# A change to a kernel

A Trainium2 kernel in raw Bass. Each change is traced through the code before it is run; then its result is given, and at the end why.

## The inputs

From the reference program:

~~~python
D_MODEL = 1024
BATCH = 1
SEQ = 512
DEPTH = 2
CHUNK = 64
Q_BLOCK = 128
ROPE_THETA = 10000.0
NORM_EPS = 1e-6
A_HEADS = 4
A_QK_DIM = 64
A_V_DIM = 2 * A_QK_DIM
B_HEADS = 8
B_Q_RANK = 256
B_KV_RANK = 128
B_NOPE_DIM = 64
B_ROPE_DIM = 32
B_V_DIM = 64
C_HEADS = 16
C_HEAD_DIM = 64
C_WIDTH = C_HEADS * C_HEAD_DIM
A_Q_COLS = A_HEADS * 2 * A_QK_DIM
A_V_COLS = A_HEADS * A_V_DIM
AB_IN_SPLITS = (A_Q_COLS, A_Q_COLS, A_V_COLS, B_Q_RANK, B_KV_RANK, B_ROPE_DIM)
AB_IN_DIM = sum(AB_IN_SPLITS)
AB_OUT_DIM = A_HEADS * A_V_DIM + B_HEADS * B_V_DIM
D_FF = ((8 * D_MODEL // 3 + 255) // 256) * 256
N_EVEN = (DEPTH + 1) // 2
N_ODD = DEPTH // 2
kernel_name = "hybrid_diff_mla_stickbreak_trunk"
_drawn_inputs = setup_inputs
def setup_inputs(seed: int = 0) -> dict:
    key = jax.random.key(seed)
    keys = list(jax.random.split(key, 32))
    def dense(shape, fan_in):
        return jax.random.normal(keys.pop(), shape, jnp.float32) * fan_in ** -0.5
    def gain(shape):
        return 1.0 + 0.02 * jax.random.normal(keys.pop(), shape, jnp.float32)
    return {
        "x": jax.random.normal(keys.pop(), (BATCH, SEQ, D_MODEL), jnp.float32),
        "norm_mix": gain((DEPTH, D_MODEL)),
        "norm_ffn": gain((DEPTH, D_MODEL)),
        "ab_w_in": dense((N_EVEN, D_MODEL, AB_IN_DIM), D_MODEL),
        "a_q_norm": gain((N_EVEN, A_QK_DIM)),
        "a_k_norm": gain((N_EVEN, A_QK_DIM)),
        "a_lambda": 0.1 * jax.random.normal(keys.pop(), (N_EVEN, 4, A_QK_DIM), jnp.float32),
        "a_out_norm": gain((N_EVEN, A_V_DIM)),
        "b_q_a_norm": gain((N_EVEN, B_Q_RANK)),
        "b_w_q_b": dense((N_EVEN, B_Q_RANK, B_HEADS * (B_NOPE_DIM + B_ROPE_DIM)), B_Q_RANK),
        "b_kv_a_norm": gain((N_EVEN, B_KV_RANK)),
        "b_w_kv_b": dense((N_EVEN, B_KV_RANK, B_HEADS * (B_NOPE_DIM + B_V_DIM)), B_KV_RANK),
        "b_q_nope_norm": gain((N_EVEN, B_NOPE_DIM)),
        "b_q_rope_norm": gain((N_EVEN, B_ROPE_DIM)),
        "b_k_nope_norm": gain((N_EVEN, B_NOPE_DIM)),
        "b_k_rope_norm": gain((N_EVEN, B_ROPE_DIM)),
        "ab_w_out": dense((N_EVEN, AB_OUT_DIM, D_MODEL), AB_OUT_DIM),
        "c_w_in": dense((N_ODD, D_MODEL, 3 * C_WIDTH), D_MODEL),
        "c_w_out": dense((N_ODD, C_WIDTH, D_MODEL), C_WIDTH),
        "ffn_w_gate": dense((DEPTH, D_MODEL, D_FF), D_MODEL),
        "ffn_w_up": dense((DEPTH, D_MODEL, D_FF), D_MODEL),
        "ffn_w_down": dense((DEPTH, D_FF, D_MODEL), D_FF),
    }
def setup_inputs(seed=0):
    import zlib
    import numpy as np
    out = dict(_drawn_inputs(seed))
    spreads = {}
    factors = {'norm_ffn': 3.15,
     'a_q_norm': 4.466,
     'a_k_norm': 5.018,
     'a_out_norm': 4.832,
     'b_q_a_norm': 8.0,
     'b_kv_a_norm': 8.0,
     'b_q_nope_norm': 8.0,
     'b_q_rope_norm': 8.0,
     'b_k_nope_norm': 8.0,
     'b_k_rope_norm': 8.0}
    for name, (base, spread) in spreads.items():
        noise = np.random.default_rng([zlib.crc32(name.encode()), seed]).standard_normal(out[name].shape)
        drawn = base * np.exp(spread * noise) if base else spread * noise
        out[name] = jnp.asarray(drawn.astype(out[name].dtype))
    for name, factor in factors.items():
        out[name] = (out[name] * factor).astype(out[name].dtype)
    return out
~~~

## The kernel

This version passes the check below. Parts that the changes do not touch are left out, as marked.

~~~python
import math
import numpy as np
import concourse.bass as bass
from concourse import mybir
F32 = mybir.dt.float32
F32R = mybir.dt.float32r
ALU = mybir.AluOpType
ACT = mybir.ActivationFunctionType
AX = mybir.AxisListType.X
P = 128
D = 1024
SEQ = 512
KT = D // P
NB = SEQ // P
# ... lines 15 to 18 left out
A_HEADS, A_DIM = 4, 64
B_HEADS, B_NOPE, B_ROPE, B_V = 8, 64, 32, 64
B_QK = B_NOPE + B_ROPE
# ... lines 22 to 26 left out
LAM0 = 0.8 - 0.6 * math.exp(-0.3 * 0)
WSLOTS = 3
W_IN = KT * P
W_DOWN = HALF_F * P
WB = 2 * B_QK + P
G_LAT = 0
G_A = G_LAT + 4
G_OUT0 = G_A + 3 * A_HEADS
# ... lines 35 to 41 left out
TQ = [min(b * P, SEQ - 256) for b in range(NB)]
TW = [SEQ - q for q in TQ]
TO = [sum(TW[:b]) for b in range(NB)]
TWS = sum(TW)
MATS = ["ident", "rot_a", "rot_b", "blk64", "blk_b", "ones"]
V_GAIN = 0
V_AQ, V_AK, V_AO, V_BQL, V_BKVL, V_BQ, V_BK, V_BKR, V_LAM, V_EPS = 32, 33, 34, 35, 37, 38, 39, 40, 41, 45
# ... lines 49 to 54 left out
def trunk(nc, xt, w_in, w_b, w_down, mats, masks_a, masks_c, tabs_a, tabs_b, vecs, out, upto="all"):
    cursor = [nc.sbuf_base]
    count = [0]
    def place(name, shape, dt, at=None):
        size = 4 * int(np.prod(shape[1:]))
        off = cursor[0] if at is None else at
        off = (off + 31) // 32 * 32
        t = nc.alloc_sbuf_tensor_at(name, list(shape), dt, offset=off)
        if at is None:
            cursor[0] = off + size
        return t, off + size
    def pair(name, shape, at=None):
# ... lines 67 to 69 left out
    x, _ = place("x", [P, KT, SEQ], F32)
    wraw, _ = place("wraw", [P, WSLOTS, W_DOWN], F32)
    (whi, wlo), _ = pair("w", [P, WSLOTS, W_DOWN])
    mat, _ = place("mat", [P, len(MATS), P], F32)
# ... lines 74 to 80 stand in the diff
    phase0 = cursor[0]
    (mhi, mlo), _ = pair("mixed", [P, KT, SEQ])
    (qlhi, qllo), _ = pair("ql", [P, 2, SEQ])
    (kvhi, kvlo), _ = pair("kvl", [P, SEQ])
    tabb, _ = place("tabb", [P, 2, SEQ], F32)
    (qhi, qlo), _ = pair("q", [P, 2, SEQ])
    (khi, klo), _ = pair("k", [P, SEQ])
    (vhi, vlo), _ = pair("v", [P, NB, P])
    e1, _ = place("e1", [P, 2, SEQ], F32)
    pn0 = cursor[0]
    pn, _ = place("pn", [P, NB, SEQ], F32)
    (pthi, ptlo), _ = pair("pt", [P, TWS])
    yq, _ = place("yq", [P, SEQ], F32)
    yk, _ = place("yk", [P, SEQ], F32)
    yv, _ = place("yv", [P, SEQ], F32)
    on, _ = place("on", [P, SEQ], F32)
    sqb, _ = place("sqb", [P, SEQ], F32)
    tb, _ = place("tb", [P, SEQ], F32)
    assert cursor[0] <= nc.sbuf_usable_end, cursor[0]
    taba, end = place("taba", [P, 2, SEQ], F32, at=phase0 + 4 * 4 * SEQ)
    rope_keep, end = place("rope_keep", [P, SEQ], F32, at=end)
# ... lines 102 to 104 left out
    rawm, _ = place("rawm", [P, 2, 256], F32, at=pn0 + 12 * SEQ)
    sqn, end = place("sqn", [P, 2, SEQ], F32, at=pn0)
    ssum, _ = place("ssum", [P, SEQ], F32, at=end)
# ... lines 108 to 131 left out
    bank = [nc.alloc_psum_tensor(f"bank{i}", [P, SEQ], F32) for i in range(8)]
    sems = {}
    def S(name):
        if name not in sems:
            sems[name] = nc.alloc_semaphore(name)
        return sems[name]
# ... lines 138 to 140 left out
    M = {n: mat[:, i, :] for i, n in enumerate(MATS)}
    def v(col, n=1, rows=P):
        return vec[0:rows, col:col + n]
    def tile_at(t, k, rows=slice(0, P)):
# ... lines 145 to 151 left out
    def at_head(ph, what, value):
        a_only = {"e": 2 * NB, "mx": 2 * NB, "qlo": 2, "qhi": 2, "whi": 0, "wlo": 0, "q": 0, "kv": 0}
        of_a = A_HEADS * (NB if what in ("s", "nm", "r", "p", "tr", "phi", "plo") else a_only.get(what, 1))
        of_r = 1 if what in ("qsq", "qss", "qln", "qrs", "qt", "qrot", "qc", "qs", "qy2") else 0
        return S("head_" + what), value + (0 if ph == "r" else of_r) + (of_a if ph == "b" else 0)
    def slot(g_static):
        return g_static % WSLOTS
# ... lines 159 to 161 left out
    def split_hi(act, g, s, use, width=W_IN):
# ... lines 163 to 170 left out
    def split_lo(pool, g, s, width):
        pool.wait_ge(S("w_hi"), g + 1)
        nc.gpsimd.tensor_tensor(wlo[:, s, 0:width], wraw[:, s, 0:width], whi[:, s, 0:width],
                                ALU.subtract).then_inc(S("w_lo"), 1)
    def project(pe, g, s, out_bank, src_hi, src_lo, first=None):
# ... lines 176 to 184 left out
        for kt in range(n):
            last = nc.tensor.matmul(out_bank, wlo[:, s, kt * P:(kt + 1) * P], src_hi[kt],
                                    start=False, stop=(kt == n - 1))
        last.then_inc(S("chunk_done"), 1)
    h_hi = [hhi[:, k, :] for k in range(KT)]
# ... lines 190 to 203 stand in the diff
                last = nc.tensor.matmul(bank[b][:, i * nh:(i + 1) * nh], src[0:rows, i * P:(i + 1) * P],
                                        cols[0:rows, :], start=(n == 0), stop=(n == len(sources) - 1))
        last.then_inc(S("rs_sum"), 1)
    def rs_mean_dve(dve, r, scale, nh, b):
        dve.wait_ge(S("rs_sum"), r + 1)
        nc.vector.tensor_scalar(tiny[:, T_M:T_M + NB * nh], bank[b][:, 0:NB * nh], scale, EPS, ALU.mult,
                                ALU.add).then_inc(S("rs_mean"), 1)
    def rs_act(act, r, nh):
        m, y = tiny[:, T_M:T_M + NB * nh], tiny[:, T_Y:T_Y + NB * nh]
        act.wait_ge(S("rs_mean"), r + 1)
        nc.scalar.activation(y, m, ACT.Ln).then_inc(S("rs_ln"), 1)
        act.wait_ge(S("rs_ln"), r + 1)
        nc.scalar.activation(y, y, ACT.Exp, scale=-0.5).then_inc(S("rs_exp"), 1)
    def rs_newton_dve(dve, r, nh, slot=0):
        m, y, a, z = (tiny[:, t:t + NB * nh] for t in (T_M, T_Y, T_A, T_Z[slot]))
        dve.wait_ge(S("rs_exp"), r + 1)
        nc.vector.tensor_tensor(a, m, y, ALU.mult).then_inc(S("rs_my"), 1)
        dve.wait_ge(S("rs_my"), r + 1)
        nc.vector.tensor_tensor(a, a, y, ALU.mult).then_inc(S("rs_myy"), 1)
        dve.wait_ge(S("rs_myy"), r + 1)
# ... lines 224 to 234 stand in the diff
        last.then_inc(S("rs_spread"), 1)
    def norm_act(act, n, d):
        if d >= 2:
            act.wait_ge(*at_norm(n, "sum", max(1, d - 2)))
        nc.scalar.activation(sqn[:, d % 2, :], x[:, d, :], ACT.Square).then_inc(S("norm_sq"), 1)
        nc.scalar.activation(hhi[:, d, :], x[:, d, :], ACT.Copy,
                             scale=v(V_GAIN + KT * n + d)).then_inc(S("norm_hi"), 1)
    def norm_dve(dve, n, d):
        dve.wait_ge(*at_norm(n, "hi", d + 1))
# ... lines 244 to 401 left out
    PJ = (2, 3)
    MMB = 4
    TRB = (5, 6)
    OB = 7
    KSB, KMB = 0, 1
# ... lines 407 to 420 left out
        rows = P if ph == "a" else B_QK
# ... lines 422 to 429 left out
    T_MX, T_NM, T_L, T_R, T_RL = 0, 8, 16, 24, 32
    T_LAM, T_OG = 42, 43
# ... lines 432 to 483 left out
    def ptrans_act(act, ph, u, kb):
        act.wait_ge(*at_head(ph, "tr", u * NB + (kb + 1)))
        nc.scalar.activation(pt_slice(pthi, kb), bank[TRB[kb % 2]][:, kb * P:SEQ], ACT.Copy).then_inc(S("head_phi"), 1)
    def ptrans_dve(dve, ph, u, kb):
        dve.wait_ge(*at_head(ph, "phi", u * NB + (kb + 1)))
        nc.vector.tensor_tensor(pt_slice(ptlo, kb), bank[TRB[kb % 2]][:, kb * P:SEQ], pt_slice(pthi, kb),
                                ALU.subtract).then_inc(S("head_plo"), 1)
    def values_pe(pe, ph, u, kb):
        pe.wait_ge(*at_head(ph, "plo", u * NB + (kb + 1)))
        dv = P if ph == "a" else B_V
        for n, (a, c) in enumerate(((vhi, pthi), (vhi, ptlo), (vlo, pthi))):
            last = nc.tensor.matmul(bank[OB][0:dv, TQ[kb]:SEQ], a[:, kb, 0:dv], c[:, TO[kb]:TO[kb] + TW[kb]],
                                    start=(kb == 0 and n == 0), stop=(kb == NB - 1 and n == 2))
        if kb == NB - 1:
            last.then_inc(S("head_o"), 1)
    def vtrans_pe(pe, ph, u):
        pe.wait_ge(*at_head(ph, "vy", u + 1))
        for b in range(NB):
            last = nc.tensor.transpose(bank[TRB[0]][:, b * P:(b + 1) * P], yv[:, b * P:(b + 1) * P], M["ident"])
        last.then_inc(S("head_vt"), 1)
    def v_parts(ph, t):
        dv, at = (P, 0) if ph == "a" else (B_V, P - B_V)
        src = bank[TRB[0]][:].rearrange("p (b n) -> p b n", n=P)[:, :, at:at + dv]
        return t[:, :, 0:dv], src
    def v_act(act, ph, u):
        act.wait_ge(*at_head(ph, "vt", u + 1))
        o, i = v_parts(ph, vhi)
        nc.scalar.activation(o, i, ACT.Copy).then_inc(S("head_vhi"), 1)
    def v_dve(dve, ph, u):
        dve.wait_ge(*at_head(ph, "vhi", u + 1))
        o, i = v_parts(ph, vlo)
        nc.vector.tensor_tensor(o, i, v_parts(ph, vhi)[0], ALU.subtract).then_inc(S("head_vlo"), 1)
    def a_osum_pe(pe, u):
        pe.wait_ge(*at_head("a", "osq", u + 1))
        rs_sum_pe(rs_a(u, "out"), [(sqb, P)], M["ones"][:, 0:1], 1, KSB)
    def a_osq_act(act, u):
        act.wait_ge(*at_head("a", "o", u + 1))
        nc.scalar.activation(sqb[:], bank[OB][:], ACT.Square).then_inc(S("head_osq"), 1)
    def a_mhi_act(act, u):
        act.wait_ge(*at_head("a", "on", u + 1))
        nc.scalar.activation(tile_at(mhi, u), as3(on[:], u), ACT.Copy).then_inc(S("head_mhi"), 1)
    def a_out_dve(dve, u):
        nc.vector.tensor_scalar(on[:], bank[OB][:], tiny[:, T_OG:T_OG + 1], None, ALU.mult).then_inc(S("head_og2"), 1)
        rs_newton_dve(dve, rs_a(u, "out"), 1)
        dve.wait_ge(*at_head("a", "og2", u + 1))
        dve.wait_ge(S("rs_spread"), rs_a(u, "out") + 1)
        nc.vector.tensor_tensor(on[:], on[:], bank[MMB][:], ALU.mult).then_inc(S("head_on"), 1)
    def a_mlo_dve(dve, u):
        dve.wait_ge(*at_head("a", "mhi", u + 1))
        nc.vector.tensor_tensor(tile_at(mlo, u), as3(on[:], u), tile_at(mhi, u),
                                ALU.subtract).then_inc(S("head_mlo"), 1)
        dve.wait_ge(*at_head("a", "mlo", u + 1))
    def qk_sum_pe(pe, ph, t, u, r, rows, m, nh, b):
        pe.wait_ge(*at_head(ph, t + "sq", u + 1))
        rs_sum_pe(r, [(sqb, rows)], M[m][:, 0:64 * nh:64], nh, b)
    def qk_rot_pe(pe, ph, t, u, rows, m):
        pe.wait_ge(*at_head(ph, t + "t", u + 1))
        nc.tensor.matmul(bank[MMB][0:rows, :], M[m][0:rows, 0:rows], tb[0:rows, :], start=True,
                         stop=True).then_inc(S(f"head_{t}rot"), 1)
    def qk_t_dve(dve, ph, t, u, r, rows, y, gain, b, out):
# ... lines 544 to 552 stand in the diff
        nc.vector.tensor_tensor(tb[0:rows, :], bank[MMB][0:rows, :], tab[0:rows, 1, :], ALU.mult).then_inc(S(f"head_{t}s"), 1)
        dve.wait_ge(*at_head(ph, t + "s", u + 1))
        nc.vector.tensor_tensor(y[0:rows, :], y[0:rows, :], tb[0:rows, :], ALU.add).then_inc(S(f"head_{t}y2"), 1)
        dve.wait_ge(*at_head(ph, t + "y2", u + 1))
    def a_proj_pe(pe, u, t):
        c = "qkv".index(t)
        g = u * 3 + (G_A + c)
        if t == "q" and not (isinstance(u, int) and u == 0):
            pe.wait_ge(*at_head("a", "vy", u))
        if t == "v":
            pe.wait_ge(*at_head("a", "qy", u + 1))
        project(pe, g, slot(G_A + c), bank[PJ[c % 2]][:], h_hi, h_lo)
    def a_y_dve(dve, u, t):
# ... lines 566 to 571 stand in the diff
        nc.scalar.activation(sqb[:], (yq, yk)["qk".index(t)][:], ACT.Square).then_inc(S(f"head_{t}sq"), 1)
    def a_qslot_act(act, u):
        act.wait_ge(*at_head("a", "qy2", u + 1))
        if not (isinstance(u, int) and u == 0):
            act.wait_ge(*at_head("a", "s", u * NB))
        for j in range(2):
            r = slice(64 * j, 64 * j + 64)
            nc.scalar.activation(qhi[r, j, :], yq[r, :], ACT.Copy).then_inc(S("head_qhi"), 1)
    def a_kslot_act(act, u):
        act.wait_ge(*at_head("a", "ky2", u + 1))
        nc.scalar.activation(khi[:], yk[:], ACT.Copy).then_inc(S("head_khi"), 1)
    def a_qslot_dve(dve, u):
        dve.wait_ge(*at_head("a", "qhi", u * 2 + 2))
# ... lines 585 to 593 stand in the diff
        src = w_b[u, :, :] if isinstance(u, int) else w_b[bass.ds(u, 1), :, :].rearrange("o p n -> p (o n)")
        sp.dma_start(bwraw[:, s, :], src).then_inc(S(f"b_in{s}"), 16)
    def b_hi_act(act, u, s, use):
        act.wait_ge(S(f"b_in{s}"), 16 * use if isinstance(use, int) else use * 16)
        nc.scalar.activation(bwhi[:, s, :], bwraw[:, s, :], ACT.Copy).then_inc(S("head_whi"), 1)
    def b_lo_pool(pool, u, s):
        pool.wait_ge(*at_head("b", "whi", u + 1))
        nc.gpsimd.tensor_tensor(bwlo[:, s, :], bwraw[:, s, :], bwhi[:, s, :], ALU.subtract).then_inc(S("head_wlo"), 1)
    def b_proj_pe(pe, u, s):
        pe.wait_ge(*at_head("b", "wlo", u + 1))
        n = 0
        for kt in range(2):
            c = slice(kt * B_QK, (kt + 1) * B_QK)
            for a, o in ((bwhi, qlhi), (bwhi, qllo), (bwlo, qlhi)):
                last = nc.tensor.matmul(bank[PJ[0]][0:B_QK, :], a[:, s, c], o[:, kt, :], start=(n == 0), stop=(n == 5))
                n += 1
        last.then_inc(S("head_q"), 1)
# ... lines 611 to 628 stand in the diff
        nc.scalar.activation(qhi[0:B_QK, 0, :], yq[0:B_QK, :], ACT.Copy).then_inc(S("head_qhi"), 1)
# ... lines 630 to 641 stand in the diff
                             ACT.Copy).then_inc(S("head_mhi"), 1)
    def head_out_dve(dve, ph, u, j, k):
        dve.wait_ge(*at_head(ph, "mhi", u + 1))
        r = slice(64 * j, 64 * j + 64)
        nc.vector.tensor_tensor(tile_at(mlo, k, r), as3(bank[OB][0:64, :], k), tile_at(mhi, k, r),
                                ALU.subtract).then_inc(S("head_mlo"), 1)
    ZB = ((0, 1, 2), (3, 4, 5))
    CP, CO = 6, 7
# ... lines 650 to 660 left out
    def c_scores_pe(pe, u, j):
# ... lines 662 to 664 left out
        for kb in range(NB):
# ... lines 666 to 670 left out
            last = nc.tensor.matmul(z[:, 0:256], ident_r[:], csmask[:, 1 if kb == 3 else 0, :], start=False,
# ... lines 672 to 680 left out
        nc.scalar.activation(a, a, ACT.Exp, scale=-1.0).then_inc(S(f"c_ex{j}"), 1)
# ... lines 682 to 693 left out
    def c_tail_pe(pe, u, j):
        pe.wait_ge(S(f"c_slo{j}"), u * 3 + 3)
        for kb in range(NB):
            b, o = ZAT[kb]
            for src in range(kb, NB):
                w = TW[src]
                z = bank[ZB[j][b]][:, o + TW[kb] - w:o + TW[kb]]
                for t in (cshi, cslo):
                    last = nc.tensor.matmul(z, cmats[:, 0 if src == kb else 1, :], t[j][:, TO[src]:TO[src] + w],
# ... lines 703 to 760 left out
            last = nc.tensor.transpose(bank[CO][:, b * P:(b + 1) * P], cyv[:, b * P:(b + 1) * P], M["ident"])
# ... lines 762 to 769 left out
    with nc.Block() as block:
        @block.sync
        def _(sp):
# ... lines 773 to 779 left out
            def run(g0, n, src, first, width):
# ... lines 781 to 822 left out
        def _(pool):
            def run(g0, n, width):
# ... lines 825 to 831 left out
                for k in range(loops * WSLOTS, n):
                    split_lo(pool, g0 + k, slot(g0 + k), width)
            split_lo(pool, 0, 0, W_IN)
            for d in range(1, KT):
# ... lines 836 to 847 stand in the diff
            for L, g_first in ((0, G_FFN0), (1, G_FFN1)):
                run(g_first + 3, 2 * HALF_F - 3, W_IN)
                run(g_first + 2 * HALF_F, KT, W_DOWN)
                run(g_first + FFN_HALF, 2 * HALF_F, W_IN)
# ... lines 852 to 865 left out
        def _(act):
# ... lines 867 to 870 left out
            act.dma_start(tabb[:], tabs_b[:, :, :]).then_inc(S("tabb_in"), 16)
            act.dma_start(taba[:], tabs_a[:, :, :]).then_inc(S("taba_in"), 16)
            act.wait_ge(S("vec_in"), 16)
            for d in range(KT):
                act.wait_ge(S(f"x_in{d}"), 16)
                norm_act(act, 0, d)
# ... lines 877 to 883 stand in the diff
            nc.scalar.activation(sqb[:], yq[:], ACT.Square).then_inc(S("l_sq"), 1)
            hi_static(act, 4)
            act.wait_ge(S("l_y"), 2)
            nc.scalar.activation(tb[:], yk[:], ACT.Square).then_inc(S("l_sq"), 1)
# ... lines 888 to 890 left out
            nc.scalar.activation(sqb[:], yv[:], ACT.Square).then_inc(S("l_sq"), 1)
# ... lines 892 to 901 left out
            def a_act(u, nxt, hi):
# ... lines 903 to 932 left out
                if nxt is not None:
                    v_act(act, "a", nxt)
                if u is not None:
                    a_mhi_act(act, u)
# ... lines 937 to 982 stand in the diff
            act.preload_act_table_set("natural_log_exp_and_others")
            rs_act(act, RS_NORM[2], 1)
            def c_act(u, nxt, hi):
# ... lines 986 to 1022 left out
        def _(dve):
# ... lines 1024 to 1028 left out
            nc.vector.memset(ptlo[:, TO[3]:TO[3] + P].bitcast(F32), 0.0)
            dve.wait_ge(S("mat_in"), 16)
            nc.vector.tensor_copy(ident_r[:], M["ident"])
# ... lines 1032 to 1046 stand in the diff
                dve.wait_ge(S("chunk_done"), c + 1)
                nc.vector.tensor_tensor((yq, yk, yv)[c][:], bank[(2, 3, 0)[c]][:], rstd[:], ALU.mult).then_inc(S("l_y"), 1)
            rs_mean_dve(dve, RS_QL, 1.0 / B_QRANK, 1, MMB)
            rs_newton_dve(dve, RS_QL, 1)
            dve.wait_ge(S("rs_spread"), RS_QL + 1)
            for k in range(2):
                y = (yq, yk)[k]
                nc.vector.scalar_tensor_tensor(y[:], y[:], v(V_BQL + k), bank[MMB][:], ALU.mult, ALU.mult).then_inc(S("l_n"), 1)
# ... lines 1055 to 1058 left out
            nc.vector.tensor_tensor(yq[:], bank[1][:], rstd[:], ALU.mult).then_inc(S("l_y"), 1)
            rs_mean_dve(dve, RS_KVL, 1.0 / B_KVRANK, 1, 5)
            rs_newton_dve(dve, RS_KVL, 1)
            dve.wait_ge(S("rs_spread"), RS_KVL + 1)
            nc.vector.scalar_tensor_tensor(yv[:], yv[:], v(V_BKVL), bank[6][:], ALU.mult, ALU.mult).then_inc(S("l_n"), 1)
            dve.wait_ge(S("l_hi"), 3)
            nc.vector.tensor_tensor(kvlo[:], yv[:], kvhi[:], ALU.subtract).then_inc(S("l_lo"), 1)
            dve.wait_ge(S("tabb_in"), 16)
# ... lines 1067 to 1073 stand in the diff
            dve.wait_ge(S("taba_in"), 16)
            def a_dve(u, nxt):
                def softmax(b):
                    softmax_dve(dve, "a", u, b, A_SCALE)
# ... lines 1078 to 1088 left out
                if nxt is not None:
                    rs_mean_dve(dve, rs_a(nxt, "q"), 1.0 / A_DIM, 2, OB)
                if u is not None:
                    probs_dve(dve, "a", u, 3)
                if nxt is not None:
# ... lines 1094 to 1100 stand in the diff
                    rs_mean_dve(dve, rs_a(nxt, "k"), 1.0 / A_DIM, 2, KSB)
                if u is not None:
                    ptrans_dve(dve, "a", u, 1)
                if nxt is not None:
                    qk_rope_dve(dve, "a", "q", nxt, P, yq, taba)
# ... lines 1106 to 1112 stand in the diff
                    qk_rope_dve(dve, "a", "k", nxt, P, yk, taba)
# ... lines 1114 to 1121 stand in the diff
                if nxt is not None:
                    v_dve(dve, "a", nxt)
                if u is not None:
                    a_mlo_dve(dve, u)
# ... lines 1126 to 1184 stand in the diff
                nc.vector.memset(t[64:128, 0, :].bitcast(F32), 0.0)
                nc.vector.memset(t[0:64, 1, :].bitcast(F32), 0.0)
            dve.wait_ge(S("crawm_in"), 16)
# ... lines 1188 to 1223 left out
            out_dve(dve, G_OUT1, 1, 3)
            ffn_dve(dve, 1, 3, None)
        @block.tensor
# ... lines 1227 to 1233 stand in the diff
            project(pe, 1, 1, bank[3][:], h_hi, h_lo)
            rs_spread_pe(pe, RS_NORM[0], 1, MMB)
            project(pe, 2, 2, bank[0][:], h_hi, h_lo)
# ... lines 1237 to 1242 left out
            def a_pe(u, nxt):
# ... lines 1244 to 1289 left out
                if u is not None:
                    a_osum_pe(pe, u)
                    if nxt is not None:
                        pe.wait_ge(*at_head("a", "ks", nxt + 1))
                    rs_spread_pe(pe, rs_a(u, "out"), 1, MMB)
# ... lines 1295 to 1336 stand in the diff
                if u is not None:
                    c_scores_pe(pe, u, 0)
# ... lines 1339 to 1364 left out
def constants():
# ... lines 1366 to 1373 left out
    blk64 = (i[:, None] // 64 == i[None, :] // 64).astype(f)
    blk_b = np.zeros((P, P), f)
# ... lines 1376 to 1410 left out
    rows = [chunks(w[:, 1536:1920]), chunks(kr)]
    rows.append(np.stack([chunks(aq), chunks(ak), chunks(av)], axis=1).reshape(-1, P, W_IN))
# ... lines 1413 to 1416 left out
        rows.append(np.stack([gate, up], axis=1).reshape(-1, P, W_IN))
# ... lines 1418 to 1457 left out
~~~

## The check

Each version is built for the chip and then run in the instruction-level simulator with its race detector on. The run must end, and the outputs must be finite and agree with the reference within bounds. A version can fail by a data race, a semaphore race, a deadlock, NaN or inf, wrong values, a read of memory that it has not written, or a refusal by the build. The simulator fills memory that was never written with NaN and refuses most reads of bytes that still belong to an earlier tile.

## Change 1, to the kernel above

~~~diff
--- before.py
+++ after.py
@@ -74,7 +74,7 @@
     ident_r, _ = place("ident_r", [P, P], F32R)
     cmask, _ = place("cmask", [P, 2, 256], F32R)
     vec, _ = place("vec", [P, V_N], F32)
-    tiny, _ = place("tiny", [P, 96], F32)
+    tiny, _ = place("tiny", [P, 112], F32)
     rstd, _ = place("rstd", [P, SEQ], F32)
     h0 = cursor[0]
     (hhi, hlo), _ = pair("h", [P, KT, SEQ])
@@ -190,14 +190,16 @@
     h_lo = [hlo[:, k, :] for k in range(KT)]
     m_hi = [mhi[:, k, :] for k in range(KT)]
     m_lo = [mlo[:, k, :] for k in range(KT)]
-    RS_NORM = (0, 32, 33, 34)
-    RS_QL, RS_KVL, RS_ROPE, RS_B = 1, 2, 3, 16
-    T_M, T_Y, T_A, T_Z = 48, 56, 64, (72, 88)
+    RS_NORM = (0, 24, 25, 26)
+    RS_QL, RS_KVL, RS_ROPE = 1, 2, 3
+    T_M, T_Y, T_A, T_Z = 44, 56, 68, (80, 92)
     def rs_a(u, what):
         if what == "out":
-            return RS_B - 1 if isinstance(u, int) and u == A_HEADS - 1 else u * 3 + 8
+            return 16 if isinstance(u, int) and u == A_HEADS - 1 else u * 3 + 8
         first = RS_ROPE + 1 if isinstance(u, int) and u == 0 else u * 3 + 3
         return first + (1 if what == "k" else 0)
+    def rs_b(u):
+        return 15 if isinstance(u, int) and u == 0 else u + 16
     def rs_sum_pe(r, sources, cols, nh, b):
         for i in range(NB):
             for n, (src, rows) in enumerate(sources):
@@ -224,11 +226,12 @@
         nc.vector.tensor_scalar(a, a, -0.5, 1.5, ALU.mult, ALU.add).then_inc(S("rs_step"), 1)
         dve.wait_ge(S("rs_step"), r + 1)
         nc.vector.tensor_tensor(z, a, y, ALU.mult).then_inc(S("rs_root"), 1)
-    def rs_spread_pe(pe, r, nh, b, slot=0):
+    def rs_spread_pe(pe, r, nh, b, slot=0, step=None):
         pe.wait_ge(S("rs_root"), r + 1)
         for i in range(NB):
             for j in range(nh):
-                z = tiny[:, T_Z[slot] + i * nh + j:T_Z[slot] + i * nh + j + 1]
+                col = T_Z[slot] + i * (step or nh) + j
+                z = tiny[:, col:col + 1]
                 rows = slice(j * P // nh, (j + 1) * P // nh)
                 last = nc.tensor.matmul(bank[b][rows, i * P:(i + 1) * P], z.broadcast_to([P, P // nh]),
                                         M["ident"], start=True, stop=True)
@@ -544,9 +547,9 @@
         dve.wait_ge(S("rs_spread"), r + 1)
         nc.vector.scalar_tensor_tensor(out[0:rows, :], y[0:rows, :], gain, bank[b][0:rows, :], ALU.mult,
                                        ALU.mult).then_inc(S(f"head_{t}t"), 1)
-    def qk_cos_dve(dve, ph, t, u, rows, y, tab):
-        dve.wait_ge(*at_head(ph, t + "t", u + 1))
-        nc.vector.tensor_tensor(y[0:rows, :], tb[0:rows, :], tab[0:rows, 0, :], ALU.mult).then_inc(S(f"head_{t}c"), 1)
+    def qk_cos_pool(pool, ph, t, u, rows, y, tab):
+        pool.wait_ge(*at_head(ph, t + "t", u + 1))
+        nc.gpsimd.tensor_tensor(y[0:rows, :], tb[0:rows, :], tab[0:rows, 0, :], ALU.mult).then_inc(S(f"head_{t}c"), 1)
     def qk_rope_dve(dve, ph, t, u, rows, y, tab):
         dve.wait_ge(*at_head(ph, t + "rot", u + 1))
         dve.wait_ge(*at_head(ph, t + "c", u + 1))
@@ -566,6 +569,8 @@
         c = "qkv".index(t)
         dve.wait_ge(S("chunk_done"), u * 3 + (G_A + c + 1))
         y = (yq, yk, yv)[c]
+        if t == "k" and not (isinstance(u, int) and u == 0):
+            dve.wait_ge(*at_head("a", "klo", u))
         nc.vector.tensor_tensor(y[:], bank[PJ[c % 2]][:], rstd[:], ALU.mult).then_inc(S(f"head_{t}y"), 1)
     def a_sq_act(act, u, t):
         act.wait_ge(*at_head("a", t + "y", u + 1))
@@ -585,9 +590,9 @@
         for j in range(2):
             r = slice(64 * j, 64 * j + 64)
             nc.vector.tensor_tensor(qlo[r, j, :], yq[r, :], qhi[r, j, :], ALU.subtract).then_inc(S("head_qlo"), 1)
-    def a_kslot_dve(dve, u):
-        dve.wait_ge(*at_head("a", "khi", u + 1))
-        nc.vector.tensor_tensor(klo[:], yk[:], khi[:], ALU.subtract).then_inc(S("head_klo"), 1)
+    def a_kslot_pool(pool, u):
+        pool.wait_ge(*at_head("a", "khi", u + 1))
+        nc.gpsimd.tensor_tensor(klo[:], yk[:], khi[:], ALU.subtract).then_inc(S("head_klo"), 1)
     A_SCALE = A_DIM ** -0.5
     B_SCALE = B_QK ** -0.5
     def b_load(sp, u, s):
@@ -611,18 +616,41 @@
         for n, (a, o) in enumerate(((bwhi, kvhi), (bwhi, kvlo), (bwlo, kvhi))):
             last = nc.tensor.matmul(bank[PJ[1]][:], a[:, s, 2 * B_QK:], o[:], start=(n == 0), stop=(n == 2))
         last.then_inc(S("head_kv"), 1)
-    def b_sq_act(act, u):
+    def b_q_act(act, u):
         act.wait_ge(*at_head("b", "q", u + 1))
         nc.scalar.activation(sqb[0:B_QK, :], bank[PJ[0]][0:B_QK, :], ACT.Square).then_inc(S("head_qsq"), 1)
+        act.wait_ge(*at_head("b", "qlo", u))
         nc.scalar.activation(yq[0:B_QK, :], bank[PJ[0]][0:B_QK, :], ACT.Copy).then_inc(S("head_qy"), 1)
+    def b_k_act(act, u):
         act.wait_ge(*at_head("b", "kv", u + 1))
         nc.scalar.activation(yv[:], bank[PJ[1]][:], ACT.Copy).then_inc(S("head_vy"), 1)
-    def b_ksq_act(act, u):
-        act.wait_ge(*at_head("b", "vy", u + 1))
-        nc.scalar.activation(sqb[0:B_NOPE, :], yv[0:B_NOPE, :], ACT.Square).then_inc(S("head_ksq"), 1)
+        act.wait_ge(*at_head("b", "klo", u))
+        nc.scalar.activation(yk[0:B_NOPE, :], bank[PJ[1]][0:B_NOPE, :], ACT.Square).then_inc(S("head_ksq"), 1)
+    def b_sums_pe(pe, u):
+        pe.wait_ge(*at_head("b", "qsq", u + 1))
+        pe.wait_ge(*at_head("b", "ksq", u + 1))
+        for i in range(NB):
+            c = slice(i * P, (i + 1) * P)
+            nc.tensor.matmul(bank[OB][:, 3 * i:3 * i + 2], sqb[0:B_QK, c], M["blk_b"][0:B_QK, 0:128:64],
+                             start=True, stop=True)
+            last = nc.tensor.matmul(bank[OB][:, 3 * i + 2:3 * i + 3], yk[0:B_NOPE, c],
+                                    M["blk_b"][0:B_NOPE, 0:1], start=True, stop=True)
+        last.then_inc(S("rs_sum"), 1)
+    def b_spread_k_pe(pe, u):
+        for i in range(NB):
+            col = T_Z[0] + 3 * i + 2
+            last = nc.tensor.matmul(bank[KMB][0:B_NOPE, i * P:(i + 1) * P],
+                                    tiny[:, col:col + 1].broadcast_to([P, B_NOPE]), M["ident"],
+                                    start=True, stop=True)
+        last.then_inc(S("rs_k_spread"), 1)
+    def b_q_dve(dve, u):
+        dve.wait_ge(*at_head("b", "qy", u + 1))
+        qk_t_dve(dve, "b", "q", u, rs_b(u), B_QK, yq, v(V_BQ, rows=B_QK), MMB, tb)
     def b_k_dve(dve, u):
         dve.wait_ge(*at_head("b", "vy", u + 1))
-        qk_t_dve(dve, "b", "k", u, u * 2 + (RS_B + 1), B_NOPE, yv, v(V_BK, rows=B_NOPE), KMB, yk)
+        dve.wait_ge(S("rs_k_spread"), u + 1)
+        nc.vector.scalar_tensor_tensor(yk[0:B_NOPE, :], yv[0:B_NOPE, :], v(V_BK, rows=B_NOPE),
+                                       bank[KMB][0:B_NOPE, :], ALU.mult, ALU.mult).then_inc(S("head_kt"), 1)
     def b_qslot_act(act, u):
         act.wait_ge(*at_head("b", "qy2", u + 1))
         act.wait_ge(*at_head("b", "s", u * NB))
@@ -630,12 +658,12 @@
     def b_kslot_act(act, u):
         act.wait_ge(*at_head("b", "kt", u + 1))
         nc.scalar.activation(khi[0:B_NOPE, :], yk[0:B_NOPE, :], ACT.Copy).then_inc(S("head_khi"), 1)
-    def b_qslot_dve(dve, u):
-        dve.wait_ge(*at_head("b", "qhi", u + 1))
-        nc.vector.tensor_tensor(qlo[0:B_QK, 0, :], yq[0:B_QK, :], qhi[0:B_QK, 0, :], ALU.subtract).then_inc(S("head_qlo"), 1)
-    def b_kslot_dve(dve, u):
-        dve.wait_ge(*at_head("b", "khi", u + 1))
-        nc.vector.tensor_tensor(klo[0:B_NOPE, :], yk[0:B_NOPE, :], khi[0:B_NOPE, :], ALU.subtract).then_inc(S("head_klo"), 1)
+    def b_qslot_pool(pool, u):
+        pool.wait_ge(*at_head("b", "qhi", u + 1))
+        nc.gpsimd.tensor_tensor(qlo[0:B_QK, 0, :], yq[0:B_QK, :], qhi[0:B_QK, 0, :], ALU.subtract).then_inc(S("head_qlo"), 1)
+    def b_kslot_pool(pool, u):
+        pool.wait_ge(*at_head("b", "khi", u + 1))
+        nc.gpsimd.tensor_tensor(klo[0:B_NOPE, :], yk[0:B_NOPE, :], khi[0:B_NOPE, :], ALU.subtract).then_inc(S("head_klo"), 1)
     def head_out_act(act, ph, u, j, k):
         act.wait_ge(*at_head(ph, "o", u + 1))
         nc.scalar.activation(tile_at(mhi, k, slice(64 * j, 64 * j + 64)), as3(bank[OB][0:64, :], k),
@@ -836,12 +864,33 @@
                 norm_pool(pool, 0, d)
                 if d in (3, 6):
                     split_lo(pool, d // 3, d // 3, W_IN)
-            run(3, G_OUT0, W_IN)
+            for g in range(3, G_A + 3):
+                split_lo(pool, g, slot(g), W_IN)
+            pool.wait_ge(S("tabb_in"), 16)
+            qk_cos_pool(pool, "r", "q", 0, B_QK, yq, tabb)
+            pool.wait_ge(S("taba_in"), 16)
+            def a_pool(nxt, g):
+                split_lo(pool, g, slot(G_A), W_IN)
+                qk_cos_pool(pool, "a", "q", nxt, P, yq, taba)
+                split_lo(pool, g + 1, slot(G_A + 1), W_IN)
+                qk_cos_pool(pool, "a", "k", nxt, P, yk, taba)
+                split_lo(pool, g + 2, slot(G_A + 2), W_IN)
+                a_kslot_pool(pool, nxt)
+            a_pool(0, G_A + 3)
+            with pool.Fori(1, A_HEADS) as i:
+                a_pool(i, i * 3 + (G_A + 3))
+            def b_pool(nxt):
+                qk_cos_pool(pool, "b", "q", nxt, B_QK, yq, tabb)
+                b_kslot_pool(pool, nxt)
+                b_qslot_pool(pool, nxt)
             for s in range(2):
                 b_lo_pool(pool, s, s)
+            b_pool(0)
             with pool.Fori(1, B_HEADS // 2) as i:
                 for s in range(2):
                     b_lo_pool(pool, i * 2 + s, s)
+                    b_pool(i * 2 + (s - 1))
+            b_pool(B_HEADS - 1)
             for d in range(KT):
                 split_lo(pool, G_OUT0 + d + 3, slot(G_OUT0 + d + 3), width_of(G_OUT0 + d + 3))
                 norm_pool(pool, 1, d)
@@ -877,7 +926,7 @@
                 if d in (0, 3, 6):
                     hi_static(act, d // 3)
             act.wait_ge(S("lam_sum"), 1)
-            nc.scalar.activation(tiny[:, 82:84], bank[MMB][:, 0:2], ACT.Exp).then_inc(S("lam_exp"), 1)
+            nc.scalar.activation(tiny[:, 102:104], bank[MMB][:, 0:2], ACT.Exp).then_inc(S("lam_exp"), 1)
             rs_act(act, RS_NORM[0], 1)
             hi_static(act, 3)
             act.wait_ge(S("l_y"), 1)
@@ -937,46 +986,51 @@
             a_act(None, 0, lambda c: hi_static(act, G_A + 3 + c))
             with act.Fori(0, A_HEADS - 1) as i:
                 a_act(i, i + 1, lambda c: hi_at(act, G_A + 6 + c, i, 3))
-            a_act(A_HEADS - 1, None, None)
-            act.wait_ge(*at_head("a", "s", A_HEADS * NB))
-            act.wait_ge(*at_head("r", "kept", 1))
-            nc.scalar.activation(khi[64:96, :], rope_keep[64:96, :], ACT.Copy).then_inc(S("kr_hi"), 1)
-            for s in range(2):
-                b_hi_act(act, s, s, 1)
-            b_sq_act(act, 0)
-            rs_act(act, RS_B, 2)
-            b_ksq_act(act, 0)
-            rs_act(act, RS_B + 1, 1)
-            b_qslot_act(act, 0)
-            b_kslot_act(act, 0)
-            v_act(act, "b", 0)
-            def b_act(u, nxt, s, use, j, k):
-                for b in range(NB):
-                    softmax_act(act, "b", u, b, B_SCALE)
-                if nxt is not None:
-                    b_sq_act(act, nxt)
-                    rs_act(act, nxt * 2 + RS_B, 2)
-                    b_ksq_act(act, nxt)
-                ptrans_act(act, "b", u, 0)
-                ptrans_act(act, "b", u, 1)
-                if nxt is not None:
-                    rs_act(act, nxt * 2 + (RS_B + 1), 1)
+            def b_act(ph, u, nxt, hi, out):
+                scale = A_SCALE if ph == "a" else B_SCALE
+                early = nxt is not None and ph == "b"
+                if early:
+                    b_q_act(act, nxt)
+                softmax_act(act, ph, u, 0, scale)
+                if early:
+                    b_k_act(act, nxt)
+                softmax_act(act, ph, u, 1, scale)
+                if ph == "a":
+                    for s in range(2):
+                        b_hi_act(act, s, s, 1)
+                softmax_act(act, ph, u, 2, scale)
+                softmax_act(act, ph, u, 3, scale)
+                if ph == "a":
+                    act.wait_ge(*at_head("r", "kept", 1))
+                    nc.scalar.activation(khi[64:96, :], rope_keep[64:96, :], ACT.Copy).then_inc(S("kr_hi"), 1)
+                    b_q_act(act, nxt)
+                    b_k_act(act, nxt)
+                if nxt is not None:
+                    rs_act(act, rs_b(nxt), 3)
+                ptrans_act(act, ph, u, 0)
+                if hi is not None:
+                    b_hi_act(act, None, *hi)
+                ptrans_act(act, ph, u, 1)
+                if nxt is not None:
+                    b_kslot_act(act, nxt)
+                ptrans_act(act, ph, u, 2)
                 if nxt is not None:
                     b_qslot_act(act, nxt)
-                ptrans_act(act, "b", u, 2)
-                if nxt is not None:
-                    b_kslot_act(act, nxt)
-                ptrans_act(act, "b", u, 3)
-                if use is not None:
-                    b_hi_act(act, None, s, use)
-                head_out_act(act, "b", u, j, k)
+                ptrans_act(act, ph, u, 3)
+                out()
                 if nxt is not None:
                     v_act(act, "b", nxt)
+            def a_last_out():
+                a_osq_act(act, A_HEADS - 1)
+                rs_act(act, rs_a(A_HEADS - 1, "out"), 1)
+            b_act("a", A_HEADS - 1, 0, None, a_last_out)
+            a_mhi_act(act, A_HEADS - 1)
             with act.Fori(0, B_HEADS // 2 - 1) as i:
                 for s in range(2):
-                    b_act(i * 2 + s, i * 2 + (s + 1), s, i + 2, s, i + 4)
-            b_act(B_HEADS - 2, B_HEADS - 1, 0, None, 0, 7)
-            b_act(B_HEADS - 1, None, 1, None, 1, 7)
+                    b_act("b", i * 2 + s, i * 2 + (s + 1), (s, i + 2),
+                          lambda: head_out_act(act, "b", i * 2 + s, s, i + 4))
+            b_act("b", B_HEADS - 2, B_HEADS - 1, None, lambda: head_out_act(act, "b", B_HEADS - 2, 0, 7))
+            b_act("b", B_HEADS - 1, None, None, lambda: head_out_act(act, "b", B_HEADS - 1, 1, 7))
             out_act(act, G_OUT0, 0, 1)
             rs_act(act, RS_NORM[1], 1)
             ffn_act(act, 0, 2)
@@ -1032,15 +1086,15 @@
             dve.wait_ge(S("masks_in"), 16)
             nc.vector.tensor_copy(cmask[:], rawm[:])
             dve.wait_ge(S("vec_in"), 16)
-            nc.vector.tensor_tensor(tiny[:, 80:81], v(V_LAM), v(V_LAM + 1), ALU.mult).then_inc(S("lam_prod"), 1)
-            nc.vector.tensor_tensor(tiny[:, 81:82], v(V_LAM + 2), v(V_LAM + 3), ALU.mult).then_inc(S("lam_prod"), 1)
+            nc.vector.tensor_tensor(tiny[:, 100:101], v(V_LAM), v(V_LAM + 1), ALU.mult).then_inc(S("lam_prod"), 1)
+            nc.vector.tensor_tensor(tiny[:, 101:102], v(V_LAM + 2), v(V_LAM + 3), ALU.mult).then_inc(S("lam_prod"), 1)
             nc.vector.tensor_scalar(tiny[:, T_OG:T_OG + 1], v(V_AO), 1.0 - LAM0, None, ALU.mult).then_inc(S("head_og"), 1)
             for d in range(KT):
                 norm_dve(dve, 0, d)
             dve.wait_ge(S("lam_exp"), 1)
-            nc.vector.tensor_tensor(tiny[:, 84:85], tiny[:, 82:83], tiny[:, 83:84], ALU.subtract).then_inc(S("lam_dif"), 1)
+            nc.vector.tensor_tensor(tiny[:, 104:105], tiny[:, 102:103], tiny[:, 103:104], ALU.subtract).then_inc(S("lam_dif"), 1)
             dve.wait_ge(S("lam_dif"), 1)
-            nc.vector.tensor_scalar(tiny[:, T_LAM:T_LAM + 1], tiny[:, 84:85], LAM0, None, ALU.add).then_inc(S("lam"), 1)
+            nc.vector.tensor_scalar(tiny[:, T_LAM:T_LAM + 1], tiny[:, 104:105], LAM0, None, ALU.add).then_inc(S("lam"), 1)
             dve.wait_ge(S("lam"), 1)
             norm_rstd_dve(dve, 0, MMB)
             for c in range(3):
@@ -1067,7 +1121,6 @@
             rs_mean_dve(dve, RS_ROPE, 1.0, 2, OB)
             rs_newton_dve(dve, RS_ROPE, 2)
             qk_t_dve(dve, "r", "q", 0, RS_ROPE, B_QK, yq, v(V_BKR, rows=B_QK), MMB, tb)
-            qk_cos_dve(dve, "r", "q", 0, B_QK, yq, tabb)
             qk_rope_dve(dve, "r", "q", 0, B_QK, yq, tabb)
             nc.vector.tensor_copy(rope_keep[64:96, :], yq[64:96, :]).then_inc(S("head_kept"), 1)
             dve.wait_ge(*at_head("r", "kept", 1))
@@ -1094,7 +1147,6 @@
                     rs_newton_dve(dve, rs_a(nxt, "q"), 2)
                     a_y_dve(dve, nxt, "k")
                     qk_t_dve(dve, "a", "q", nxt, rs_a(nxt, "q"), P, yq, v(V_AQ), MMB, tb)
-                    qk_cos_dve(dve, "a", "q", nxt, P, yq, taba)
                 if u is not None:
                     ptrans_dve(dve, "a", u, 0)
                 if nxt is not None:
@@ -1106,7 +1158,6 @@
                     rs_newton_dve(dve, rs_a(nxt, "k"), 2, 1)
                     a_y_dve(dve, nxt, "v")
                     qk_t_dve(dve, "a", "k", nxt, rs_a(nxt, "k"), P, yk, v(V_AK), KMB, tb)
-                    qk_cos_dve(dve, "a", "k", nxt, P, yk, taba)
                 if u is not None:
                     ptrans_dve(dve, "a", u, 2)
                 if nxt is not None:
@@ -1114,8 +1165,6 @@
                     a_qslot_dve(dve, nxt)
                 if u is not None:
                     ptrans_dve(dve, "a", u, 3)
-                if nxt is not None:
-                    a_kslot_dve(dve, nxt)
                 if u is not None:
                     rs_mean_dve(dve, rs_a(u, "out"), 1.0 / (2 * A_DIM), 1, KSB)
                     a_out_dve(dve, u)
@@ -1126,59 +1175,51 @@
             a_dve(None, 0)
             with dve.Fori(0, A_HEADS - 1) as i:
                 a_dve(i, i + 1)
-            a_dve(A_HEADS - 1, None)
-            dve.wait_ge(S("kr_hi"), 1)
-            nc.vector.tensor_tensor(klo[64:96, :], rope_keep[64:96, :], khi[64:96, :], ALU.subtract).then_inc(S("kr_lo"), 1)
-            rs_mean_dve(dve, RS_B, 1.0, 2, OB)
-            rs_newton_dve(dve, RS_B, 2)
-            rs_mean_dve(dve, RS_B + 1, 1.0 / B_NOPE, 1, KSB)
-            rs_newton_dve(dve, RS_B + 1, 1, 1)
-            dve.wait_ge(*at_head("b", "qy", 1))
-            qk_t_dve(dve, "b", "q", 0, RS_B, B_QK, yq, v(V_BQ, rows=B_QK), MMB, tb)
-            qk_cos_dve(dve, "b", "q", 0, B_QK, yq, tabb)
-            b_k_dve(dve, 0)
-            qk_rope_dve(dve, "b", "q", 0, B_QK, yq, tabb)
-            b_qslot_dve(dve, 0)
-            b_kslot_dve(dve, 0)
-            v_dve(dve, "b", 0)
-            def b_dve(u, nxt, j, k):
-                def softmax(b):
-                    softmax_dve(dve, "b", u, b, B_SCALE)
-                softmax(0)
-                softmax(1)
-                probs_dve(dve, "b", u, 0)
-                softmax(2)
-                probs_dve(dve, "b", u, 1)
-                softmax(3)
-                probs_dve(dve, "b", u, 2)
-                probs_dve(dve, "b", u, 3)
-                if nxt is not None:
-                    rs_mean_dve(dve, nxt * 2 + RS_B, 1.0, 2, OB)
-                    rs_newton_dve(dve, nxt * 2 + RS_B, 2)
-                ptrans_dve(dve, "b", u, 0)
-                if nxt is not None:
-                    rs_mean_dve(dve, nxt * 2 + (RS_B + 1), 1.0 / B_NOPE, 1, KSB)
-                ptrans_dve(dve, "b", u, 1)
-                if nxt is not None:
-                    rs_newton_dve(dve, nxt * 2 + (RS_B + 1), 1, 1)
-                    dve.wait_ge(*at_head("b", "qy", nxt + 1))
-                    qk_t_dve(dve, "b", "q", nxt, nxt * 2 + RS_B, B_QK, yq, v(V_BQ, rows=B_QK), MMB, tb)
-                    qk_cos_dve(dve, "b", "q", nxt, B_QK, yq, tabb)
+            def b_dve(ph, u, nxt, out):
+                scale = A_SCALE if ph == "a" else B_SCALE
+                early = nxt is not None and ph == "b"
+                softmax_dve(dve, ph, u, 0, scale)
+                softmax_dve(dve, ph, u, 1, scale)
+                probs_dve(dve, ph, u, 0)
+                if ph == "a":
+                    probs_dve(dve, ph, u, 1)
+                softmax_dve(dve, ph, u, 2, scale)
+                if ph == "b":
+                    probs_dve(dve, ph, u, 1)
+                softmax_dve(dve, ph, u, 3, scale)
+                if early:
+                    rs_mean_dve(dve, rs_b(nxt), 1.0, 3, OB)
+                probs_dve(dve, ph, u, 2)
+                probs_dve(dve, ph, u, 3)
+                if ph == "a":
+                    dve.wait_ge(S("kr_hi"), 1)
+                    nc.vector.tensor_tensor(klo[64:96, :], rope_keep[64:96, :], khi[64:96, :],
+                                            ALU.subtract).then_inc(S("kr_lo"), 1)
+                    rs_mean_dve(dve, rs_b(nxt), 1.0, 3, OB)
+                if nxt is not None:
+                    rs_newton_dve(dve, rs_b(nxt), 3)
+                ptrans_dve(dve, ph, u, 0)
+                if nxt is not None:
+                    b_q_dve(dve, nxt)
                     b_k_dve(dve, nxt)
+                ptrans_dve(dve, ph, u, 1)
+                if nxt is not None:
                     qk_rope_dve(dve, "b", "q", nxt, B_QK, yq, tabb)
-                    b_qslot_dve(dve, nxt)
-                ptrans_dve(dve, "b", u, 2)
-                if nxt is not None:
-                    b_kslot_dve(dve, nxt)
-                ptrans_dve(dve, "b", u, 3)
-                head_out_dve(dve, "b", u, j, k)
+                ptrans_dve(dve, ph, u, 2)
+                ptrans_dve(dve, ph, u, 3)
+                out()
                 if nxt is not None:
                     v_dve(dve, "b", nxt)
+            def a_last_out():
+                rs_mean_dve(dve, rs_a(A_HEADS - 1, "out"), 1.0 / (2 * A_DIM), 1, KSB)
+                a_out_dve(dve, A_HEADS - 1)
+            b_dve("a", A_HEADS - 1, 0, a_last_out)
+            a_mlo_dve(dve, A_HEADS - 1)
             with dve.Fori(0, B_HEADS // 2 - 1) as i:
                 for s in range(2):
-                    b_dve(i * 2 + s, i * 2 + (s + 1), s, i + 4)
-            b_dve(B_HEADS - 2, B_HEADS - 1, 0, 7)
-            b_dve(B_HEADS - 1, None, 1, 7)
+                    b_dve("b", i * 2 + s, i * 2 + (s + 1), lambda: head_out_dve(dve, "b", i * 2 + s, s, i + 4))
+            b_dve("b", B_HEADS - 2, B_HEADS - 1, lambda: head_out_dve(dve, "b", B_HEADS - 2, 0, 7))
+            b_dve("b", B_HEADS - 1, None, lambda: head_out_dve(dve, "b", B_HEADS - 1, 1, 7))
             out_dve(dve, G_OUT0, 0, 1)
             ffn_dve(dve, 0, 1, 2)
             for t in (cqhi, cqlo):
@@ -1227,7 +1268,7 @@
         def _(pe):
             pe.wait_ge(S("mat_in"), 16)
             pe.wait_ge(S("lam_prod"), 2)
-            nc.tensor.matmul(bank[MMB][:, 0:2], M["ones"], tiny[:, 80:82], start=True, stop=True).then_inc(S("lam_sum"), 1)
+            nc.tensor.matmul(bank[MMB][:, 0:2], M["ones"], tiny[:, 100:102], start=True, stop=True).then_inc(S("lam_sum"), 1)
             project(pe, 0, 0, bank[2][:], h_hi, h_lo, need_h(pe, 0))
             pe.wait_ge(S("lam_exp"), 1)
             norm_pe(pe, 0, MMB)
@@ -1295,42 +1336,40 @@
             a_pe(None, 0)
             with pe.Fori(0, A_HEADS - 1) as i:
                 a_pe(i, i + 1)
-            a_pe(A_HEADS - 1, None)
-            b_proj_pe(pe, 0, 0)
-            qk_sum_pe(pe, "b", "q", 0, RS_B, B_QK, "blk_b", 2, OB)
-            qk_sum_pe(pe, "b", "k", 0, RS_B + 1, B_NOPE, "blk64", 1, KSB)
-            rs_spread_pe(pe, RS_B, 2, MMB)
-            rs_spread_pe(pe, RS_B + 1, 1, KMB, 1)
-            qk_rot_pe(pe, "b", "q", 0, B_QK, "rot_b")
-            vtrans_pe(pe, "b", 0)
-            def b_pe(u, nxt, s):
+            def b_pe(ph, u, nxt, s):
+                if nxt is not None and ph == "b":
+                    b_proj_pe(pe, nxt, s)
                 for b in range(NB):
-                    scores_pe(pe, "b", u, b)
-                if nxt is not None:
-                    b_proj_pe(pe, nxt, s)
-                    qk_sum_pe(pe, "b", "q", nxt, nxt * 2 + RS_B, B_QK, "blk_b", 2, OB)
-                ptrans_pe(pe, "b", u, 0)
-                if nxt is not None:
-                    qk_sum_pe(pe, "b", "k", nxt, nxt * 2 + (RS_B + 1), B_NOPE, "blk64", 1, KSB)
-                ptrans_pe(pe, "b", u, 1)
-                if nxt is not None:
-                    rs_spread_pe(pe, nxt * 2 + RS_B, 2, MMB)
-                    rs_spread_pe(pe, nxt * 2 + (RS_B + 1), 1, KMB, 1)
-                values_pe(pe, "b", u, 0)
+                    scores_pe(pe, ph, u, b)
+                if nxt is not None:
+                    if ph == "a":
+                        b_proj_pe(pe, nxt, s)
+                    b_sums_pe(pe, nxt)
+                ptrans_pe(pe, ph, u, 0)
+                if nxt is not None:
+                    rs_spread_pe(pe, rs_b(nxt), 2, MMB, step=3)
+                    b_spread_k_pe(pe, nxt)
+                ptrans_pe(pe, ph, u, 1)
+                values_pe(pe, ph, u, 0)
                 if nxt is not None:
                     qk_rot_pe(pe, "b", "q", nxt, B_QK, "rot_b")
-                ptrans_pe(pe, "b", u, 2)
-                values_pe(pe, "b", u, 1)
-                ptrans_pe(pe, "b", u, 3)
-                values_pe(pe, "b", u, 2)
-                values_pe(pe, "b", u, 3)
+                ptrans_pe(pe, ph, u, 2)
+                values_pe(pe, ph, u, 1)
+                ptrans_pe(pe, ph, u, 3)
+                values_pe(pe, ph, u, 2)
+                values_pe(pe, ph, u, 3)
                 if nxt is not None:
                     vtrans_pe(pe, "b", nxt)
+            b_pe("a", A_HEADS - 1, 0, 0)
+            a_osum_pe(pe, A_HEADS - 1)
+            pe.wait_ge(*at_head("b", "qs", 1))
+            rs_spread_pe(pe, rs_a(A_HEADS - 1, "out"), 1, MMB)
+            pe.wait_ge(S("kr_lo"), 1)
             with pe.Fori(0, B_HEADS // 2 - 1) as i:
                 for s in range(2):
-                    b_pe(i * 2 + s, i * 2 + (s + 1), 1 - s)
-            b_pe(B_HEADS - 2, B_HEADS - 1, 1)
-            b_pe(B_HEADS - 1, None, None)
+                    b_pe("b", i * 2 + s, i * 2 + (s + 1), 1 - s)
+            b_pe("b", B_HEADS - 2, B_HEADS - 1, 1)
+            b_pe("b", B_HEADS - 1, None, None)
             out_pe(pe, G_OUT0, 0, at_head("b", "mlo", B_HEADS))
             ffn_pe(pe, 0, 1)
             def c_pe(u, nxt):
~~~

### Trace

1. The hunks in order.
- `tiny` grows from 96 to 112 columns.
- The `rs_*` round numbers are renumbered; `T_M, T_Y, T_A` become 44, 56, 68 and `T_Z` becomes (80, 92); `rs_b` is new.
- `rs_spread_pe` gains `step`.
- The cos product moves to GpSimd as `qk_cos_pool`.
- `a_y_dve` for "k" waits on `head_klo`.
- `a_kslot` moves to GpSimd.
- New: `b_q_act`, `b_k_act` (squares into `yk`), `b_sums_pe` (bank 7), `b_spread_k_pe` (bank 1, `rs_k_spread`), `b_q_dve`; `b_k_dve` changes.
- `b_qslot` and `b_kslot` move to GpSimd.
- The pool program gains `a_pool` and `b_pool`.
- The lambda scratch moves to columns 100 to 104.
- The last A head is merged into `b_act`, `b_dve` and `b_pe`; the `qk_cos_dve` and `a_kslot_dve` calls go.

2. Columns of `tiny`. With nh=3 each region takes 12 columns: 44-55, 56-67, 68-79, 80-91. `T_Z[1]` is used with nh=2 only, columns 92-99. The lambda columns 100-104 and `T_LAM, T_OG` = 42, 43 lie outside all of these.

3. Round numbers. Rounds 0-3 are the prologue. Head 0 q, k take 4, 5; `rs_a(1,"q")`=6, k=7, out(0)=8; then 9, 10, 11; then 12, 13, 14. `rs_b(0)`=15, out(3)=16, `rs_b(1..7)`=17..23, norms 24-26. On PE, `b_sums_pe(0)` precedes `a_osum_pe(3)`, so 15 comes before 16. ACT and DVE follow the same order. The numbering is contiguous.

4. Pool split count. `G_A`=4 and `G_OUT0`=16. The old `run(3, G_OUT0)` covers chunks 3..18, since the later loop starts at `G_OUT0 + 0 + 3`=19. The new code covers 3..6, then 7..9, then 10..18 for i=1..3. Slots: `slot(4)`=1=7%3, matching. All pool operands are in SBUF, so none breaks the PSUM ban.

5. Counter offsets. `at_head("b","qlo",0)` = 4·2 = 8, the A total of `a_qslot_dve`; later values add one per `b_qslot_pool`. "klo" gives 4+u, fed by four `a_kslot_pool` and then the B heads. "qc" has `of_r`=1, fed by the "r" call on pool. "kt" and "ksq" give 4+u+1. Each count is met.

6. Can the pool order deadlock? Pool runs `b_lo_pool(0)`, `b_lo_pool(1)`, `b_pool(0)`, then `b_lo(2)`, `b_pool(1)`, `b_lo(3)`, `b_pool(2)`, through `b_lo(7)`, `b_pool(6)`, `b_pool(7)`. `b_lo(2)` needs `head_whi`=3, raised in `b_act` for u=0 after `ptrans_act(0)`; that needs PE scores of head 0, which need `qlo`/`klo` from `b_pool(0)`, already issued. `b_proj_pe(2)` opens `b_pe` for u=1 and needs `wlo`=3 only. No cycle appears. In `a_pool(0)`, chunk 7 needs its `w_hi` from `a_act(None, 0, ...)`, whose body is left out.

7. Overwrite of `bwhi` slot 0 with head 2. ACT has passed `b_k_act(0)`, which waited on `head_kv`, so the head 0 projection is complete; `b_lo_pool(0)` preceded that projection through `wlo`. The write is ordered.

8. `yk` in the B phase. `b_k_act` writes it after `klo` of the previous head, so the pool read is done. ACT's own earlier read in the kslot copy raised `khi`, which pool waited on. PE reads `yk` in `b_sums_pe` after `ksq`; `b_k_dve` rewrites it after `rs_k_spread`, which PE raises later than those matmuls. The chain holds.

9. `yq` and `tb`. `b_q_act(0)` writes `yq` after `qlo`=8. Pool writes `yq` after `head_qt`, raised by the instruction that read `yq`. `qk_rope_dve` overwrites `tb` after "rot" and "c". The next `tb` write by `qk_t_dve` follows rope's `y2` wait. In the A phase `qk_t_dve` for "k" follows `qk_rope_dve` for "q" likewise. Closed by those waits.

10. `yv` in `b_k_act`. The write `activation(yv[:], bank[PJ[1]][:], Copy)` for head nxt has prior readers `vtrans_pe(nxt-1)` and `b_k_dve(nxt-1)`. ACT's `v_act(nxt-1)` waited on `vt`. `b_kslot_act(nxt-1)` waited on `kt`. Both are covered.

11. Does the early `b_proj_pe(nxt)` overwrite banks 2 and 3 safely? Its only printed wait is `wlo`. The earlier ACT readers are `b_q_act(u)` and `b_k_act(u)`. The last bank 3 read raises `ksq`, waited on in `b_sums_pe(u)`. The last bank 2 read is the `yq` copy raising `qy`; DVE waits on `qy` before raising `qt`, and `qk_rot_pe` waits on `qt`. Ordered. For u=3 of A, `b_proj_pe(0)` follows the scores; `a_y_dve(3,"v")` read bank 2 before `vy`, awaited in `vtrans_pe`. Whether the scores use banks 2 or 3 is left out; if they do, the early projection would clash with them.

12. Bank 7 in `b_sums_pe(nxt)`. The previous readers are `head_out_act(u-1)` and `head_out_dve(u-1)`. PE waits on `ksq`; on ACT, `b_k_act(nxt)` follows `softmax_act(u,0)`, which is fed by DVE's softmax step issued after `head_out_dve(u-1)`. For B, `head_out_dve` has no trailing wait on its own `mlo`, and the softmax bodies are left out. The old `qk_sum_pe` into `OB` stood at the same place after the scores; the deciding lines are unprinted. Each matmul has `start=True, stop=True` on disjoint columns, so nothing accumulates. `values_pe(u,0)` follows `rs_spread_pe`, which waited on `rs_root`, after the mean read bank 7.

13. Last A head, bank 0. `a_osum_pe(3)` writes bank 0 after `osq`, and `rs_mean_dve(16, KSB)` reads it. PE passes `rs_root`=17 before the B scores, so the read is done. `sqb` was read by `b_sums_pe(0)` before `head_o`, which `a_osq_act` awaits. Next, `b_q_act(1)` rewrites `sqb` after ACT passed `rs_act(16)`, downstream of `rs_sum`.

14. Bank 4 and `T_Z[0]`. The spread of round 16 waits on `qs`=6, so rope's read of bank 4 is complete. Newton 16 rewrites columns 80-83 after DVE waited on `rs_spread`=16 and `rs_k_spread`=1. `qk_rot_pe` writes bank 4 after `qt`. `b_spread_k_pe` writes bank 1 after `rs_root` of a Newton step that comes after the fourth softmax exp on ACT's `rs_act` chain, so score readers appear finished.

15. `khi[64:96]` write in the last A head. The old wait on "s"=16 is gone, but `softmax_act(3,3)` precedes it and depends on the last scores. A second reader is new: `a_kslot_pool(3)` reads `khi`; the scores need `klo`, by a wait that is left out. If `scores_pe` took `klo` order from a DVE semaphore only, a race follows; the semaphore `head_klo` existed before, which suggests it is awaited. `khi[0:64]` is rewritten by `b_kslot_act` after the scores too.

16. Scale of the k mean. The old code used `blk64` with scale `1/B_NOPE`; the new uses `M["blk_b"][0:64, 0:1]` with scale 1.0. The q path already used `blk_b` with scale 1.0 for nope and rope parts, so column 0 must hold 1/64 on rows 0-63. The k sum becomes a mean. The step-3 columns 3i, 3i+1, 3i+2 match both spread functions.

17. `yq` in the A phase. `a_y_dve(nxt,"q")` follows `a_qslot_dve` on DVE, unchanged; pool's write was awaited through "qc". `tabb` and `taba` are awaited on pool. `b_hi_act` now writes `bwhi` during the last A head; its placement is left out and may alias phase memory still live, which stays a risk.

18. Weighing. No printed line gives a certain fault. The riskiest new access is the ACT write of squares into `yk` against the pool read, closed by `act.wait_ge(*at_head("b", "klo", u))`. The remaining exposure is a data race through unprinted lines (score banks, `bwhi` placement, bank 7). The forecast is a pass.

Verdict before the run: it passes the check (chance of passing: 57 in 100).

### Result

The version passed the check.

## Why change 1 passed

A near version failed with a data race:

~~~text
RaceCondition: Serialization hazard (Pool instruction with Q7 core 4 reading SBUF partitions 64-79 then Pool instruction with Q7 core 0 reading SBUF partitions 64-79): the earlier instruction is Pool instruction #25 and engine Pool is only synchronized with Pool instructions through #22 when the current instruction issues; two Q7 cores both reading, or both writing, the same 16 SBUF partitions at the same time can corrupt data and hang the Pool engine (seen on trn2 hardware). Make the Pool engine wait for the earlier instruction's completion before it issues the current one.
Earlier instruction:
[cut]
~~~

From that version to this one:

~~~diff
--- before.py
+++ after.py
@@ -570,6 +570,6 @@
         dve.wait_ge(S("chunk_done"), u * 3 + (G_A + c + 1))
         y = (yq, yk, yv)[c]
-        if t != "v" and not (isinstance(u, int) and u == 0):
-            dve.wait_ge(*at_head("a", "qlo", u * 2) if t == "q" else at_head("a", "klo", u))
+        if t == "k" and not (isinstance(u, int) and u == 0):
+            dve.wait_ge(*at_head("a", "klo", u))
         nc.vector.tensor_tensor(y[:], bank[PJ[c % 2]][:], rstd[:], ALU.mult).then_inc(S(f"head_{t}y"), 1)
     def a_sq_act(act, u, t):
@@ -586,9 +586,9 @@
         act.wait_ge(*at_head("a", "ky2", u + 1))
         nc.scalar.activation(khi[:], yk[:], ACT.Copy).then_inc(S("head_khi"), 1)
-    def a_qslot_pool(pool, u):
-        pool.wait_ge(*at_head("a", "qhi", u * 2 + 2))
+    def a_qslot_dve(dve, u):
+        dve.wait_ge(*at_head("a", "qhi", u * 2 + 2))
         for j in range(2):
             r = slice(64 * j, 64 * j + 64)
-            nc.gpsimd.tensor_tensor(qlo[r, j, :], yq[r, :], qhi[r, j, :], ALU.subtract).then_inc(S("head_qlo"), 1)
+            nc.vector.tensor_tensor(qlo[r, j, :], yq[r, :], qhi[r, j, :], ALU.subtract).then_inc(S("head_qlo"), 1)
     def a_kslot_pool(pool, u):
         pool.wait_ge(*at_head("a", "khi", u + 1))
@@ -876,5 +876,4 @@
                 qk_cos_pool(pool, "a", "k", nxt, P, yk, taba)
                 split_lo(pool, g + 2, slot(G_A + 2), W_IN)
-                a_qslot_pool(pool, nxt)
                 a_kslot_pool(pool, nxt)
             a_pool(0, G_A + 3)
@@ -1164,8 +1163,7 @@
                 if nxt is not None:
                     qk_rope_dve(dve, "a", "k", nxt, P, yk, taba)
+                    a_qslot_dve(dve, nxt)
                 if u is not None:
                     ptrans_dve(dve, "a", u, 3)
-                if nxt is not None:
-                    pass
                 if u is not None:
                     rs_mean_dve(dve, rs_a(u, "out"), 1.0 / (2 * A_DIM), 1, KSB)
~~~

The change moves four subtractions or products onto GpSimd with no Pool-to-Pool wait between neighbours. As to the serialization hazard of the message, it holds because every printed Pool operand starts at partition 0: `y[0:rows, :]`, `klo[:]`, `qlo[0:B_QK, 0, :]`, `klo[0:B_NOPE, :]`. The same Q7 core therefore serves the same 16 partitions in each instruction.

The A-phase `qlo` subtraction, which has another start, `r = slice(64 * j, 64 * j + 64)`, stays on VectorE in `a_qslot_dve`, which has no Q7 cores.

The near version ran that loop as `a_qslot_pool`. Cores are counted from the operand's start partition, so at j=1 core 0 reads partitions 64-79, which core 4 reads in any full-height instruction from partition 0. The rule comes from the message: two Q7 cores must not both read, or both write, the same 16 partitions without a wait. The Trainium skill, GPSIMD Engine Reference, adds that consecutive Pool instructions are no barrier between cores.

The message does not name the pair. Likely #25 is `split_lo(pool, g + 2, ...)` and #22 is the q `qk_cos_pool`, three instructions earlier. The only wait in `a_qslot_pool`, on `qhi`, reaches back by the printed lines through `qy2` and `qc` to that product and no later. That hazard is real on trn2. The passing version on a chip: not run.

The trace in hindsight. No single step decided it: steps 3 to 5 (rounds 0 to 26, chunks 3 to 18, counter offsets) and 8 to 10 (the `yk`, `yq`, `yv` waits) recount correctly and carry the pass.

The trace missed the risk that the near version met. Step 4 checked Pool operands for PSUM alone, and no step checked their start partitions. Step 18 ranked the `yk` write first.

Steps 6, 11, 12, 14, 15 and 17 rested on left-out lines, and step 16 inferred the `blk_b` values. The result settles these for the simulator: score banks, bank 7, `bwhi` placement, the `klo` wait and the k scale raised no fault.

To carry over. When elementwise work moves from VectorE to GpSimd, check the start partition of each moved instruction against its Pool neighbours. A slice read from start 64 puts another Q7 core on partitions that a full-height start-0 instruction also reads, and it needs a wait that covers that instruction's completion, or an explicit drain.
